# A change to a kernel

A Trainium2 kernel in Tile. Each change is traced through the code before it is run; then its result is given, and at the end why.

## The inputs

From the reference program:

~~~python
D_MODEL = 1024
BATCH = 1
SEQ = 512
DEPTH = 2
N_MIXERS = 2
N_ATTN_LAYERS = (DEPTH + 1) // 2
N_RWKV_LAYERS = DEPTH // 2
DA_HEADS = 8
DA_HEAD_DIM = D_MODEL // (2 * DA_HEADS)
DA_QBLOCK = 128
RMS_EPS = 1e-5
RW_HEAD = 64
RW_HEADS = D_MODEL // RW_HEAD
RW_DECAY_LORA = max(32, int(round(1.8 * D_MODEL ** 0.5 / 32)) * 32)
RW_AAA_LORA = max(32, int(round(1.8 * D_MODEL ** 0.5 / 32)) * 32)
RW_MV_LORA = max(32, int(round(1.3 * D_MODEL ** 0.5 / 32)) * 32)
RW_GATE_LORA = max(32, int(round(0.6 * D_MODEL ** 0.8 / 32)) * 32)
RW_GN_EPS = 64e-5
MOE_GROUPS = 4
MOE_EPG = 8
MOE_EXPERTS = MOE_GROUPS * MOE_EPG
MOE_TOPK = 2
MOE_HIDDEN = D_MODEL // 2
MOE_BLOCK = 128
DEEPNORM_ALPHA = (2 * DEPTH) ** 0.25
DEEPNORM_BETA = (8 * DEPTH) ** -0.25
LN_EPS = 1e-5
kernel_name = 'hybrid_diffattn_rwkv7_hmoe_deepnorm'
~~~

The reference program's inputs, by name, type and shape:

~~~text
x: float32 [1, 512, 1024]
ln1_g: float32 [2, 1024]
ln1_b: float32 [2, 1024]
ln2_g: float32 [2, 1024]
ln2_b: float32 [2, 1024]
attn_w_qkv: float32 [1, 1024, 3072]
attn_w_o: float32 [1, 1024, 1024]
attn_lambda: float32 [1, 4, 64]
attn_subln_g: float32 [1, 128]
rw_mu: float32 [1, 6, 1024]
rw_w_rkv: float32 [1, 3, 1024, 1024]
rw_w_o: float32 [1, 1024, 1024]
rw_w0: float32 [1, 1024]
rw_w1: float32 [1, 1024, 64]
rw_w2: float32 [1, 64, 1024]
rw_a0: float32 [1, 1024]
rw_a1: float32 [1, 1024, 64]
rw_a2: float32 [1, 64, 1024]
rw_g1: float32 [1, 1024, 160]
rw_g2: float32 [1, 160, 1024]
rw_k_k: float32 [1, 1024]
rw_k_a: float32 [1, 1024]
rw_r_k: float32 [1, 16, 64]
rw_lnx_g: float32 [1, 1024]
rw_lnx_b: float32 [1, 1024]
rw_v0: float32 [0, 1024]
rw_v1: float32 [0, 1024, 32]
rw_v2: float32 [0, 32, 1024]
moe_rg_w: float32 [2, 1024, 4]
moe_rg_b: float32 [2, 4]
moe_re_w: float32 [2, 1024, 32]
moe_re_b: float32 [2, 32]
moe_w_gu: float32 [2, 32, 1024, 1024]
moe_w_down: float32 [2, 32, 512, 1024]
~~~

## The kernel

This version passes the check below. Parts that the changes do not touch are left out, as marked.

~~~python
import collections
import math
from contextlib import ExitStack
import concourse.bass as bass
import concourse.tile as tile
from concourse import mybir
from concourse.bass_types import dram_disjoint_views
from concourse.masks import make_identity
F32 = mybir.dt.float32
BF16 = mybir.dt.bfloat16
F32R = mybir.dt.float32r
I32 = mybir.dt.int32
# ... lines 13 to 17 left out
DRAM = bass.MemoryType.DRAM
P = 128
D = 1024
T = 512
NT = T // P
# ... lines 23 to 27 left out
G = 4
# ... lines 29 to 35 left out
NCH = T // C
# ... lines 37 to 46 left out
class Pace:
    def __init__(self, nc):
        self.nc = nc
        self.queue = None
        self.slot, self.turn = {}, {}
        self.columns = {}
        self.heat, self.trail, self.grace, self.late = None, collections.deque(), 0.0, {}
        self.free, self.wrote, self.used, self.bank_used, self.opened = {}, {}, {}, {}, {}
        for nm in ("tensor", "vector", "scalar", "gpsimd", "sync"):
            setattr(self, nm, _Queue(self, nm))
# ... lines 57 to 69 left out
        self.slot[t.name] = (key, 0)
# ... lines 71 to 73 left out
    def bank(self):
        yield "wait", lambda: self.spare
        n = min(self.spare, key=lambda n: max(self.bank_used.get(self.all_banks[n].name, {"": 0.0}).values()))
        self.spare.remove(n)
        return self.all_banks[n]
    def two_banks(self):
        yield "wait", lambda: len(self.spare) > 1
        a = yield from self.bank()
        b = yield from self.bank()
        return [a, b]
    def drop(self, bank):
        self.spare.append(next(n for n, t in enumerate(self.all_banks) if t is bank))
# ... lines 86 to 112 left out
    def cost(self, eng, op, out, ins):
# ... lines 114 to 120 left out
        if eng == "scalar":
            return 0.05 + n * 0.00083 + (0.1 if op != "copy" and len(ins) > 1 or op == "mul" else 0)
# ... lines 123 to 127 left out
    def add(self, eng, op, args, kw):
        aps = [v for v in list(args) + list(kw.values()) if isinstance(v, bass.AP) or hasattr(v, "base_partition")]
        out, ins = aps[0], aps[1:]
        if eng == "tensor":
            out = out if isinstance(out, bass.AP) else out[:]
            first = out.offset // out.ap[0][0] if out.ap[0][0] else 0
            n = out.ap[0][1]
            size = [h for h, c in enumerate((0, C)) if first < c + C and first + n > c]
        else:
            size = math.prod((out if isinstance(out, bass.AP) else out[:]).shape) * 4 / 360e3 if eng == "sync" else 0
        self.queue.append((eng, op, args, kw, self.place(out), [self.place(v) for v in ins],
                           self.cost(eng, op, out, ins), size))
# ... lines 140 to 175 left out
    def issue(self, item):
# ... lines 177 to 191 left out
        done = self.free[eng] = t + cost
# ... lines 193 to 201 left out
        drop = lambda d, k, b: [e for e in d.get(k, ()) if e[0] & ~b]
# ... lines 203 to 205 left out
        self.wrote[key] = drop(self.wrote, key, bits) + [(bits, done, eng)]
        self.used[key] = drop(self.used, key, bits)
        for k, b in ins:
            self.used[k] = drop(self.used, k, b) + [(b, done, eng)]
    def run(self, streams, limits):
        came = {s: set() for s in limits}
        left = {s: set() for s in limits}
        live = self.live = [[n, g, [], None] for n, g in enumerate(streams)]
        while live:
# ... lines 215 to 240 left out
            if ready:
                at = [(self.start(st[2][0]), st) for st in ready]
                at = [(u + self.late.get(st[0], 0.0), st) for u, st in at]
# ... lines 244 to 251 left out
class Kernel:
    def __init__(self, ctx, tc, a, out):
        self.ctx, self.tc, self.nc, self.a, self.out = ctx, tc, tc.nc, a, out
    def psum_tile(self, pool, shape, tag, name, bufs=None, dt=F32):
        kw = {} if bufs is None else {"bufs": bufs}
        return pool.tile(shape, dt, tag=tag, name=name, **kw)
    def consts(self):
# ... lines 259 to 274 left out
        self.before = cp.tile([P, P], BF16, name="before")
        nc.vector.tensor_scalar(self.before, jp, 0.0, None, op0=ALU.is_gt)
# ... lines 277 to 291 left out
        self.dram = self.ctx.enter_context(tc.tile_pool(name="dram", bufs=1, space=DRAM))
# ... lines 293 to 296 left out
    def rsqrt_steps(self, nc, new, y, x, shape, tag, bufs=2):
# ... lines 298 to 319 left out
    def ln_factors(self, pool, st, eps, root=None):
        nc = self.nc
        col = lambda nm, n=1, dt=F32: pool.tile([P, n], dt, tag="ln" + nm, name="ln" + nm)
# ... lines 323 to 348 left out
    def ln_cols(self, src, z, f, g, b, out, lo, hi, aside):
        nc = self.nc
        mean, y, nb = f
        runs = [(src[h][:, max(lo - 512 * h, 0):min(hi - 512 * h, 512)],
                 slice(max(lo, 512 * h), min(hi, 512 * h + 512)))
# ... lines 354 to 369 left out
    def attention(self, X, xs):
        nc, tc, a = self.nc, self.tc, self.a
        with ExitStack() as s, ExitStack() as left, ExitStack() as ts, ExitStack() as sp:
            pool = lambda st, name, bufs=1, **kw: st.enter_context(
                tc.tile_pool(name=name, bufs=bufs, reuse_waits="tile", **kw))
# ... lines 375 to 385 left out
            r.pool, r.s, r.left, r.ts, r.xs = pool, s, left, ts, xs
            bp = pool(sp, "at_ps", space=PSUM)
            r.banks = [bp.tile([P, 512], F32, name=f"bank{n}") for n in range(7)]
# ... lines 389 to 395 left out
            ts.close()
# ... lines 397 to 401 left out
    def attention_streams(self, x):
        nc, tc, a, r = self.nc, self.tc, self.a, self.r
        done, LASTQ = set(), 2
        after = lambda *flags: ("wait", lambda: all(f in done for f in flags))
        halves = (slice(0, C), slice(C, P))
# ... lines 407 to 413 left out
        new = lambda shape, tag, bufs=1, dt=F32: nc.tile(pools[where[tag]], shape, dt, tag, bufs)
        keep = r.pool(r.left, "at_o")
        O = [keep.tile([P, KC, T], F32R, name=nm) for nm in ("Oh", "Ol")]
        r.ps, r.hs = ExitStack(), ExitStack()
        pools["proj"] = r.pool(r.ps, "at_p")
        X = [pools["proj"].tile([P, KC, T], F32R, name=nm) for nm in ("xh", "xl")]
        for t in O + X:
            nc.watch(t, t.name)
        def front():
# ... lines 423 to 434 left out
            sub, ls, nlam = (one.tile([P, n], F32, name=nm) for nm, n in (("sub", 1), ("ls", 2), ("nlam", 1)))
# ... lines 436 to 449 left out
        def turned():
            for i in range(NT):
                for h in range(2):
                    b = yield from nc.bank()
                    pt = b.rearrange("p (k c) -> p k c", c=P)
                    for k in range(4):
                        nc.tensor.transpose(pt[:, k], x[:, i, (4 * h + k) * P:(4 * h + k + 1) * P], self.ident)
                    ks, ts = slice(4 * h, 4 * h + 4), slice(i * P, (i + 1) * P)
                    self.split(pt, X[0][:, ks, ts], X[1][:, ks, ts])
                    yield
                    nc.drop(b)
# ... lines 461 to 485 left out
        def values():
            yield after("turned")
            for hf in range(2):
                banks = []
                for i in range(NT):
                    b = yield from nc.bank()
# ... lines 492 to 502 left out
                for i in range(NT):
                    (nc.scalar.copy if i % 2 else nc.vector.tensor_copy)(r.V[:, i, hf * 512:(hf + 1) * 512], banks[i])
                    yield
                    nc.drop(banks[i])
            done.add("values")
        def products():
            yield after("turned")
            for n, (j, h, g) in enumerate(parts):
                if j == "v":
                    continue
                yield after(("split", n))
                wh, wl = ready[n]
                if g == 0:
                    bank = yield from nc.bank()
                for q, (wt, xt) in enumerate(((wh, X[0]), (wl, X[0]), (wh, X[1]))):
                    for k in range(4):
                        nc.tensor.matmul(bank, lhsT=wt[:, k], rhs=xt[:, 4 * g + k], start=g + q + k == 0,
                                         stop=g == 1 and q == 2 and k == 3)
                yield
                done.add(("part", n))
                if g:
                    sums[j, h] = bank
                    done.add(("sum", j, h))
        tiles = {}
        def operands():
            yield after("heads")
            for h in range(DA_HEADS):
                if h >= 2:
                    yield after(*(("soft", h - 2, i) for i in range(NT)))
                Qs, KD, KL = new([P, 2, T], "Qs", 2, F32R), new([P, 2, T], "KD", 2, F32R), new([P, T], "KL", 2, F32R)
                yield after(("sum", 0, h))
                b = sums[0, h]
                for c, p in enumerate(halves):
                    nc.scalar.copy(Qs[p, c], b[p])
# ... lines 537 to 539 left out
                nc.drop(b)
                yield after(("sum", 1, h))
                b = sums[1, h]
                for c, p in enumerate(halves):
                    nc.scalar.copy(KD[p, c], b[p])
# ... lines 545 to 547 left out
                nc.drop(b)
# ... lines 549 to 554 left out
        def head(h, i):
# ... lines 556 to 559 left out
            ts = slice(i * P, n)
            S = yield from nc.two_banks()
            for c, p in enumerate(halves):
                o = S[c][:, 0:n]
                nc.tensor.matmul(o, lhsT=Qs[:, c, ts], rhs=KD[:, c, 0:n], start=True, stop=False)
                nc.tensor.matmul(o, lhsT=Qs[p, c, ts], rhs=KL[p, 0:n], start=False, stop=False)
                nc.tensor.matmul(o[:, i * P:n], lhsT=self.identb, rhs=self.cmask, start=False, stop=True)
            mx, sm = new([P, 2], "mx", 4), new([P, 2], "sm", 4)
            pr = new([P, 2, T], "p", 3)
# ... lines 569 to 574 left out
            for b in S:
                nc.drop(b)
# ... lines 577 to 583 left out
            b = yield from nc.bank()
            for j in range(i + 1):
                nc.tensor.transpose(b[:, j * P:(j + 1) * P], pr[:, 0, j * P:(j + 1) * P], self.ident)
            aT = new([P, T], "aT", 2)
            (nc.scalar.copy if i % 2 else nc.vector.tensor_copy)(aT[:, 0:n], b[:, 0:n])
            yield
            nc.drop(b)
            yield "out", "soft", NT * h + i
            if i == 0:
                yield after("values")
                outs[h] = yield from nc.bank()
# ... lines 595 to 600 left out
        def norm(h):
# ... lines 602 to 611 left out
            nc.drop(outs[h])
            b = yield from nc.bank()
# ... lines 614 to 618 left out
            nc.drop(b)
            done.add(("o", h))
        def space():
# ... lines 622 to 630 left out
            r.op2 = r.pool(r.ts, "at_op2", 2, side="right")
            op = r.pool(r.ts, "at_one", side="right")
            *r.x1T, r.rest = (op.tile([P, D], F32, name=nm) for nm in ("x1Ta", "x1Tb", "rest"))
# ... lines 634 to 657 left out
        def out(hf, i, qs, last):
            cs, ts = slice(hf * 512, (hf + 1) * 512), slice(i * P, (i + 1) * P)
# ... lines 660 to 664 left out
            b = yield from nc.bank()
            for q in qs:
                for k in (2 * q, 2 * q + 1):
                    yield after(("o", k), ("piece", hf, q))
                    wh, wl = (t[:, k % 2] for t in pieces[hf, q])
                    for j, (t, w) in enumerate(((0, wh), (0, wl), (1, wh))):
                        nc.tensor.matmul(b, lhsT=O[t][:, k, ts], rhs=w, start=k == 2 * qs[0] and j == 0,
# ... lines 672 to 679 left out
            nc.drop(b)
            yield "out", stage, n
            done.add(("z" if last else "z0", hf, i))
        def tail(i):
            yield after(("z", 0, i), ("z", 1, i), "gb", "parts")
            yield from self.to_router(i, x, r.gb, done, 768 if i == NT - 1 else 512)
            if i == NT - 1:
                self.give(1)
                yield
# ... lines 689 to 694 left out
        streams += [tail(i) for i in range(NT)]
        streams += [operands(), weights(), products(), space(), out_weights()]
# ... lines 697 to 700 left out
    def to_router(self, i, x, gb, done, cut):
# ... lines 702 to 718 left out
        for end in self.moe_route(i, x, r.x1T[i % len(r.x1T)], r.op2, ps):
# ... lines 720 to 723 left out
            if steps == 3:
                for b in two:
                    nc.drop(b)
# ... lines 727 to 735 left out
        tiles = [pool.tile([P, 2 * D], F32, name=f"ring{self.rings}_{j}") for j in range(n)][::-1]
# ... lines 737 to 768 left out
    def plan_expert(self, e):
        a, li = self.a, self.m.li
        es = slice(e, e + 1) if isinstance(e, int) else bass.ds(e, 1)
# ... lines 772 to 780 left out
    def moe_begin(self, s, side="right"):
        nc, tc, a, m = self.nc, self.tc, self.a, self.m
        li = m.li
        m.tb = s.enter_context(tc.tile_pool(name=f"moe_t{li}", bufs=1, side=side, reuse_waits="tile"))
# ... lines 785 to 808 left out
    def moe_sums(self):
        m, tc = self.m, self.tc
        m.pps = ExitStack()
        pp = m.pps.enter_context(tc.tile_pool(name=f"moe_pp{m.li}", bufs=1, space=PSUM, side="right",
                                            reuse_waits="tile"))
        m.pp = pp.tile([P, NT + 3, E], F32, name="pp")
    def moe_exact(self, i, x1, r, eng):
# ... lines 816 to 818 left out
        nc.scalar.copy(m.part(0, i), x)
        eng.tensor_tensor(r, x, m.part(0, i), op=ALU.subtract)
        yield True
        nc.scalar.copy(m.part(1, i), r)
        nc.gpsimd.tensor_tensor(m.part(2, i), r, m.part(1, i), op=ALU.subtract)
        yield True
    def moe_route(self, i, x1, x1T, wk, ps):
        nc, m = self.nc, self.m
        x1T = x1T.rearrange("p (k c) -> p k c", c=P)
        for h in range(2):
            pt = ps.tile([P, 4, P], F32, tag="rt", name="rt")
            for k in range(4):
                nc.tensor.transpose(pt[:, k], x1[:, i, (4 * h + k) * P:(4 * h + k + 1) * P], self.ident)
            nc.scalar.copy(x1T[:, 4 * h:4 * h + 4], pt)
# ... lines 833 to 838 left out
        nc.scalar.copy(lt, pl[0:NL, 0:P])
# ... lines 840 to 844 left out
        col = lambda nm, n: wk.tile([P, n], F32, tag="rc" + nm, name="rc" + nm)
# ... lines 846 to 874 left out
    def moe_experts(self, x1, kept=()):
        nc, tc, a, m = self.nc, self.tc, self.a, self.m
        li, tb = m.li, m.tb
        yd = self.dram.tile([4 * T, 512], F32, name=f"yd{li}")
# ... lines 879 to 882 left out
        with ExitStack() as s2:
            wk = s2.enter_context(tc.tile_pool(name=f"moe_k{li}", bufs=2, reuse_waits="tile"))
            ps = s2.enter_context(tc.tile_pool(name=f"moe_ps{li}", bufs=2, space=PSUM, reuse_waits="tile"))
# ... lines 886 to 894 left out
            def spread(dst, src):
                for q, copy in enumerate((nc.scalar.copy, nc.vector.tensor_copy)):
                    cs = slice(q * 256, (q + 1) * 256)
                    copy(dst[:, cs].rearrange("p (j c) -> p j c", j=2), src[:, cs].rearrange("p (c j) -> p j c", j=2))
# ... lines 899 to 909 left out
            def turn(xg):
                pt = ps.tile([P, 4, P], F32, tag="pt", name="xgt_ps", bufs=1)
                for f in range(4):
                    nc.tensor.transpose(pt[:, f], xg[:, f * P:(f + 1) * P], self.ident)
                xgT = wk.tile([P, 4, P], F32, tag="xgT", name="xgT")
                nc.scalar.copy(xgT[:, 0:2], pt[:, 0:2])
                nc.vector.tensor_copy(xgT[:, 2:4], pt[:, 2:4])
# ... lines 917 to 936 left out
            def down(hT, w, slots, dst):
                py = ps.tile([P, 512], F32, tag="py", name="py")
# ... lines 939 to 942 left out
                y = late["y"].tile([P, 512], F32, tag="ys", name="y")
                gate, sidx = slots
                nc.vector.tensor_scalar(y, py, gate, None, op0=ALU.mult)
                nc.gpsimd.indirect_dma_start(
                    out=dst, out_offset=bass.IndirectOffsetOnAxis(ap=sidx, axis=0), in_=y, in_offset=None,
                    bounds_check=4 * T - 1, oob_is_err=False)
            late = {}
# ... lines 950 to 956 left out
            with tc.manual_schedule():
# ... lines 958 to 963 left out
                for e in range(E):
# ... lines 965 to 968 left out
                    if e == 0:
                        next(table)
                        late["y"] = s2.enter_context(tc.tile_pool(name=f"moe_y{li}", bufs=3, side="right",
# ... lines 972 to 978 left out
            among = lambda t, ts: any(t is u for u in ts)
# ... lines 980 to 985 left out
            self.overflow(lambda *x: turn(pick(choose(*x))), up, down, yd, wk, late["y"], ps)
        m.yd, m.x1, m.tiles = yd, x1, own[:NT + 1]
        m.pps.close()
    def routes(self):
        nc, tc, m = self.nc, self.tc, self.m
        tb = m.tb
        with tc.tile_pool(name=f"rt{m.li}", bufs=1, side="right", reuse_waits="tile") as one:
# ... lines 993 to 1003 left out
            sg = one.tile([P, NT, G], F32, name="sg")
            nc.vector.tensor_tensor(sg, m.L[:, :, 0:G], m.mx[:, 0].unsqueeze(2).to_broadcast([P, NT, G]),
                                    op=ALU.subtract)
            nc.scalar.activation(sg, sg, AF.Exp)
# ... lines 1008 to 1017 left out
            nc.vector.tensor_reduce(gp, sg, axis=AX.X, op=ALU.add)
# ... lines 1019 to 1032 left out
            pt = m.pp[:, NT + 1:]
            for j in range(2):
                for i in range(NT):
                    nc.tensor.matmul(pt.rearrange("p a e -> p (a e)"), lhsT=Pm[j * NT + i],
                                     rhs=m.VAL[:, j, i].rearrange("p a e -> p (a e)"),
                                     start=j + i == 0, stop=j == 1 and i == NT - 1)
            m.sidx, m.gate = self.tables(tb, one, pt, 2, "t")
            m.ov = tb.tile([P, E], F32, name="ov")
            nc.vector.tensor_scalar(m.ov, cnt, float(2 * C), None, op0=ALU.is_gt)
            for q in range(3, T // C):
# ... lines 1043 to 1050 left out
    def tables(self, tb, one, pt, nb, nm):
        nc = self.nc
        n = nb * C
        ne = pt.shape[2]
        sf = one.tile([P, ne], F32, name="sf" + nm)
        nc.vector.tensor_scalar(sf[:n], pt[:n, 0], BIG_TOK, None, op0=ALU.add)
        gs = one.tile([P, ne], F32, name="gs" + nm)
        nc.vector.tensor_scalar(gs[:n], pt[:n, 1], 1.0 / ALPHA, None, op0=ALU.mult)
        sidx, gate = [], []
        for b in range(nb):
            ix = tb.tile([P, ne], I32, name=f"sidx{nm}{b}")
            gt = tb.tile([P, ne], F32, name=f"gate{nm}{b}")
            r = slice(b * C, (b + 1) * C)
            for hf in range(2):
                o = slice(hf * C, (hf + 1) * C)
                nc.vector.tensor_scalar(ix[o], sf[r], 2.0, float(hf), op0=ALU.mult, op1=ALU.add)
                nc.vector.tensor_copy(gt[o], gs[r])
            sidx.append(ix)
            gate.append(gt)
        return sidx, gate
    def overflow(self, tokens, up, down, yd, wk, yp, ps):
        nc, tc, m = self.nc, self.tc, self.m
        NJ = 2 * T // C
        nov = nc.values_load(m.nov[0:1, 0:1], min_val=0, max_val=NJ)
        with tc.If(nov > 0):
# ... lines 1076 to 1089 left out
            with tc.For_i(0, nov, 1) as j:
# ... lines 1091 to 1111 left out
                pt = ps.tile([C, 2, 1], F32, tag="pt", name="otab", bufs=1)
                for n in range(2 * NT):
                    Pm = wk.tile([P, C], F32, tag="Pm", name="Pm")
                    nc.vector.tensor_scalar(Pm, self.iota_f[:, 0:C], pm[:, n:n + 1], None, op0=ALU.is_equal)
                    nc.tensor.matmul(pt.rearrange("p a e -> p (a e)"), lhsT=Pm, rhs=ve[:, n],
                                     start=n == 0, stop=n == 2 * NT - 1)
                sidx, gate = self.tables(wk, wk, pt, 1, "o")
# ... lines 1119 to 1129 left out
    def combine_streams(self, m, wk, done, out=None):
        nc = self.nc
        yv = m.yd.rearrange("(t r) n -> t (r n)", r=4)
        halves = slice(0, 512), slice(512, D)
# ... lines 1134 to 1172 left out
        def end(i):
            yield ("wait", lambda: all(("cols", i, v) in done for v in (False, True)))
            for b in m.zs[2 * i:2 * i + 2]:
                if any(b is t for t in nc.all_banks):
                    nc.drop(b)
# ... lines 1178 to 1196 left out
    def eight_banks(self, s):
# ... lines 1198 to 1201 left out
        return [banks.tile([P, 512], F32, name=f"bank{n}") for n in range(7)] + [more.tile([P, 512], F32, name="bank7")]
    def rwkv_consts(self, pool, early):
        nc, tc = self.nc, self.tc
        keep = lambda shape, name: pool.tile(shape, F32, name=name)
        with tc.tile_pool(name="rk_c", bufs=1) as tp:
# ... lines 1207 to 1244 left out
            for q in range(2):
                cq = slice(q * C, (q + 1) * C)
                nc.vector.tensor_tensor(r.cen[:, cq], self.ident[:, cq],
                                        r.cen[:, P + q:P + q + 1].to_broadcast([P, C]), op=ALU.subtract)
            self.rst = early.tile([P, T], F32, name="rst")
# ... lines 1250 to 1259 left out
    def split(self, raw, hi, lo, eng=None):
        nc = self.nc
        nc.scalar.copy(hi, raw)
        (eng or nc.vector).tensor_tensor(lo, raw, hi.bitcast(F32), op=ALU.subtract)
    def rwkv(self, x, xs):
        nc, tc, a = self.nc, self.tc, self.a
        with ExitStack() as s, ExitStack() as left, ExitStack() as sp:
            pool = lambda st, name, bufs=1, **kw: st.enter_context(
                tc.tile_pool(name=name, bufs=bufs, reuse_waits="tile", **kw))
# ... lines 1269 to 1271 left out
            r.QR, r.RS = ([four.tile([P, 2 * D], F32, name=f"{nm}{n}") for n in range(2)] for nm in ("QR", "RS"))
# ... lines 1273 to 1279 left out
            r.sg = mid.tile([P, T], F32, name="sg")
            r.sg2 = mid.tile([32, T], F32, name="sg2")
# ... lines 1282 to 1285 left out
            r.xa = [[r.vp.tile([P, T], F32R, name=f"xa{q}{k}") for k in range(KC)] for q in range(2)]
# ... lines 1287 to 1290 left out
                r.banks, r.after = before.zs[0:7], before
                r.cb = pool(xs, "cb", NT)
            else:
                r.banks = self.eight_banks(sp)[0:7]
                self.eighth.close()
                self.moe_sums()
            with tc.manual_schedule():
                self.nc = Pace(nc)
                self.nc.heat = self.ident
                self.rwkv_streams(x, xs)
                self.nc = nc
            sp.close()
            self.places.append(r.scratch)
            self.fill()
            self.moe_experts(r.x)
            with ExitStack() as banks:
                with tc.manual_schedule():
                    self.combine_start(self.eight_banks(banks))
                self.combine(self.out[0])
                self.eighth.close()
        self.places.clear()
    def rwkv_streams(self, x, xs):
        nc, tc, a, r = self.nc, self.tc, self.a, self.r
        cv, hv, xa = r.cv, r.hv, r.xa
        for t in r.QR + r.RS:
            nc.watch(t, t.name)
        nc.banks(r.banks)
        nc.watch(x, "x")
        halves = (slice(0, C), slice(C, P))
        NB, NS, LEAD = 3, 2, 3
        done = set()
        after = lambda *flags: ("wait", lambda: all(f in done for f in flags))
        pools = {}
        where = {}
        for pl, tags in ((r.vp, "wraw wh wl vt vo"), ("A", "kc rc kk wr w2h w2l nn lw th lam ep rn rnT kn_t kn_h kn_s kn_y "
                                                      "QRO BO kr tl"), (r.ep, "xm xl"),
                         ("B", "BK N nb NL ZW prod ZC F W"), ("late", "BKt Z MV vc X S T0 T1 y y2 vr rs gn_t gn_h gn_s gn_y "
                                                              "bm gt g2a g2b ln"), ("x", "yg")):
            where.update(dict.fromkeys(tags.split(), pl))
        def new(shape, tag, bufs=1, dt=F32):
            pl = where[tag]
            return nc.tile(pools[pl] if isinstance(pl, str) else pl, shape, dt, tag, bufs)
        dram = lambda shape, name: self.dram.tile(shape, F32, name=name)
        kd = [dram([P, T], f"kd{c}") for c in range(KC)]
        qd, bd, vd = ([dram([P, NT, 4, w], f"{nm}{g}") for g in range(2)] for nm, w in
                      (("qd", 4 * C), ("bd", 4 * C), ("vd", P)))
# ... lines 1337 to 1342 stand in the diff
        v8 = lambda t: t.rearrange("p (n t) -> p n t", t=C)
        bc = lambda t: t.unsqueeze(1).to_broadcast([P, NCH, C])
        def front():
            rows = r.ep.tile([96, P], F32, name="rows")
            nc.sync.dma_start(rows[0:48], a["rw_mu"][0].rearrange("n (c p) -> (n c) p", p=P))
            for j, nm in enumerate(("rw_w0", "rw_a0", "rw_k_k", "rw_k_a")):
                nc.sync.dma_start(rows[48 + 8 * j:56 + 8 * j], a[nm].rearrange("n (c p) -> (n c) p", p=P))
            nc.sync.dma_start(rows[80:88], a["rw_r_k"][0].rearrange("(c h) n -> c (h n)", h=2))
            nc.sync.dma_start(rows[88:96], a["rw_lnx_b"].rearrange("n (c p) -> (n c) p", p=P))
            b = yield from nc.bank()
            nc.tensor.transpose(b[:, 0:96], rows, self.ident[:96, :96])
            nc.vector.tensor_copy(cv.rearrange("p a c -> p (a c)"), b[:, 0:96])
            nc.vector.tensor_scalar(hv[:, 0], cv[:, 6], 0.5, None, op0=ALU.mult)
            nc.vector.tensor_scalar(hv[:, 1], cv[:, 7], 0.5, None, op0=ALU.mult)
            nc.vector.tensor_scalar(hv[:, 2], cv[:, 9], 0.5, None, op0=ALU.mult)
            nc.vector.tensor_scalar(hv[:, 3], hv[:, 2], -1.0, 1.0, op0=ALU.mult, op1=ALU.add)
            nc.vector.tensor_scalar(hv[:, 4], cv[:, 8], -1.0, None, op0=ALU.mult)
            yield
            nc.drop(b)
            done.add("cv")
            r.w1, r.a1 = (r.ep.tile([P, KC, C], F32, name=nm) for nm in ("w1", "a1"))
            nc.sync.dma_start(r.w1, a["rw_w1"][0].rearrange("(k p) n -> p k n", p=P))
            nc.sync.dma_start(r.a1, a["rw_a1"][0].rearrange("(k p) n -> p k n", p=P))
            r.g1 = r.ep.tile([P, KC, 160], F32, name="g1")
            nc.sync.dma_start(r.g1, a["rw_g1"][0].rearrange("(k p) n -> p k n", p=P))
            yield
        def turned():
            for i in range(NT):
                if r.after:
                    yield after(("x", i))
                for h in range(4):
                    b = yield from nc.bank()
                    pt = b.rearrange("p (k o c) -> p k o c", k=2, o=2)
                    for k in range(2):
                        nc.tensor.matmul(b[:, k * 2 * P:(k + 1) * 2 * P],
                                         lhsT=x[:, i, (2 * h + k) * P:(2 * h + k + 1) * P], rhs=self.turn,
                                         start=True, stop=True)
                    ks = slice(2 * (h % 2), 2 * (h % 2) + 2)
                    t, d = qf[h // 2][:, ks], sf[h // 2][:, ks]
                    lo, hi = i * P, (i + 1) * P
                    nc.scalar.copy(t[:, :, lo:hi], pt[:, :, 0])
                    nc.scalar.copy(d[:, :, lo:hi], pt[:, :, 1])
                    if i:
                        nc.vector.tensor_tensor(d[:, :, lo:lo + 1], t[:, :, lo - 1:lo], t[:, :, lo:lo + 1],
                                                op=ALU.subtract)
                    yield
                    nc.drop(b)
# ... lines 1390 to 1398 left out
            sets[0] = [[pools["A"].tile([P, T], F32R, name=f"xb{q}{k}") for k in range(KC)] for q in range(2)]
            done.add("turned")
        def mix(n, k, tag, bufs):
            t = new([P, T], tag, bufs)
# ... lines 1403 to 1437 left out
        def products(*js):
            for n, (j, b, g) in enumerate(parts):
                if j not in js:
                    continue
                yield after(("split", n), ("mix", j, 4 * g + 3))
                wh, wl = ready[n]
                if g == 0:
                    bank = yield from nc.bank()
                for q, (wt, xt) in enumerate(((wh, sets[j][0]), (wl, sets[j][0]), (wh, sets[j][1]))):
                    for k in range(4):
                        nc.tensor.matmul(bank, lhsT=wt[:, k], rhs=xt[4 * g + k], start=g + q + k == 0,
                                         stop=g == 1 and q == 2 and k == 3)
                yield
                done.add(("part", n))
                if g:
                    sums[j, b] = bank
                    done.add(("sum", j, b))
        def keep_k():
            for c in range(KC):
                yield after(("sum", 1, c))
                t = new([P, T], "kr", 1)
                nc.scalar.copy(t, sums[1, c])
                yield
                nc.drop(sums[1, c])
# ... lines 1462 to 1465 left out
        def keep_r():
            for c in range(KC):
# ... lines 1468 to 1470 left out
                rcs[c] = new([P, T], "rc", 2)
                nc.scalar.copy(rcs[c], sums[0, c])
                yield
                nc.drop(sums[0, c])
                done.add(("r", c))
        def keep_v():
            for c in range(KC):
                yield after(("sum", 2, c))
                vt = new([P, T], "vt", 1)
                nc.scalar.copy(vt, sums[2, c])
                yield
                nc.drop(sums[2, c])
                vo = new([P, NT, P], "vo", 1)
                for h in range(2):
                    b = yield from nc.bank()
                    pt = b[:, 0:2 * (P + 2)].rearrange("p (i d) -> p i d", i=2)
                    for i in range(2):
                        ts = slice((2 * h + i) * P, (2 * h + i + 1) * P)
                        nc.tensor.matmul(pt[:, i], lhsT=vt[:, ts], rhs=r.cen, start=True, stop=True)
                    nc.scalar.copy(vo[:, 2 * h:2 * h + 2], pt[:, :, 0:P])
                    nc.scalar.copy(r.vm[:, 2 * h:2 * h + 2, 2 * c:2 * c + 2], pt[:, :, P:P + 2])
                    yield
                    nc.drop(b)
                nc.sync.dma_start(vv[c // 4][c % 4][:, :, c % 4], vo)
                yield
            done.add("values")
        def lowrank():
            yield after("cv", ("xT", 0))
            pwa = yield from nc.bank()
            pg = yield from nc.bank()
            pg2 = yield from nc.bank()
# ... lines 1502 to 1515 left out
            r.sw = pools["A"].tile([P, T], F32R, name="sw")
            r.sa = pools["A"].tile([P, T], F32R, name="sa")
            for q, st in enumerate((r.sw, r.sa)):
                t = new([C, T], "tl", 1)
                nc.scalar.activation(t, pwa[q * C:(q + 1) * C], AF.Copy if q else AF.Tanh)
                nc.scalar.copy(st[0:C], t)
                nc.vector.tensor_tensor(st[C:P], t, st[0:C].bitcast(F32), op=ALU.subtract)
                yield
            for t, p in ((r.sg, pg), (r.sg2, pg2[0:32])):
# ... lines 1525 to 1527 left out
            for b in (pwa, pg, pg2):
                nc.drop(b)
# ... lines 1530 to 1534 left out
        def prep(c):
            cs, g, p = slice(c * P, (c + 1) * P), c // 4, c % 4
            yield "in", "prep", c
            yield after(("k", c))
            kc = new([P, T], "kc", 2)
# ... lines 1540 to 1543 left out
            for j, nm in enumerate(("rw_w2", "rw_a2")):
                for h in halves:
                    nc.sync.dma_start(wr[h, j], a[nm][0][:, cs])
            kk = new([P, T], "kk", 2)
            nc.scalar.activation(kk, kc, AF.Square, scale=cv[:, 8, c:c + 1])
            b = yield from nc.bank()
# ... lines 1550 to 1554 left out
            nc.drop(b)
            wh = new([P, 2, P], "w2h", 1, F32R)
            wl = new([P, 2, P], "w2l", 1, F32R)
            nc.scalar.copy(wh, wr)
            nc.vector.tensor_tensor(wl, wr, wh.bitcast(F32), op=ALU.subtract)
            def low_rank(j, st):
                b = yield from nc.bank()
# ... lines 1562 to 1564 left out
            lw = new([P, T], "lw", 2)
# ... lines 1566 to 1569 left out
            nc.drop(b)
            th = new([P, T], "th", 2)
            b = yield from low_rank(1, r.sa)
            nc.scalar.activation(th, b, AF.Tanh, bias=hv[:, 1, c:c + 1], scale=0.5)
            lam = new([P, T], "lam", 2)
            nc.vector.tensor_tensor_scan(lam, self.rst, lw, 0.0, op0=ALU.mult, op1=ALU.add)
            yield
            nc.drop(b)
# ... lines 1578 to 1589 left out
            b = yield from nc.bank()
            nc.tensor.transpose(b[0:NT * 2, 0:P], rn, self.ident)
            rnT = new([NT * 2, P], "rnT", 2)
            nc.scalar.copy(rnT, b[0:NT * 2, 0:P])
            yield
            nc.drop(b)
            pr = yield from nc.bank()
# ... lines 1597 to 1603 left out
            nc.drop(pr)
# ... lines 1605 to 1619 left out
            b = yield from nc.bank()
# ... lines 1621 to 1623 left out
            nc.drop(b)
            yield "out", "prep", c
            done.add(("prep", c))
        def space():
# ... lines 1628 to 1637 left out
            r.scratch, *more = r.first = [one.tile([P, 2 * D], F32, name=nm) for nm in ("scratch", "first", "QR2", "QR3", "wo")]
# ... lines 1639 to 1654 left out
            pools["late"] = nc.opens(r.pool(r.left, "rk_l", side="right"))
            yield
            done.add("late")
# ... lines 1658 to 1676 left out
        def unit(i, g):
# ... lines 1678 to 1695 left out
            for m in range(2):
                ns = slice(4 * m, 4 * m + 4)
                for q in range(2):
                    b = yield from nc.bank()
# ... lines 1700 to 1706 left out
                    nc.scalar.copy(N[h, ns], pq[h, :, 0])
# ... lines 1708 to 1712 left out
                    nc.drop(b)
            yield "out", "prod", u
            nb = new([P, NCH, 16], "nb")
            for k in range(4):
                o, c = slice(32 * k, 32 * k + 32), 32 * (k % 2)
# ... lines 1718 to 1720 left out
            nds[u] = dram([16, 2 * 4, NCH * 16], f"nd{u}")
# ... lines 1722 to 1725 left out
            if u >= 2:
                yield after("late")
# ... lines 1728 to 1733 left out
            else:
                BKt, Z = (new([P, NCH, 2, C], nm, NS) for nm in ("BKt", "Z"))
            for m in range(2):
                b = yield from nc.bank()
                pt = b.rearrange("p (n c) -> p n c", c=P)
                for o in range(4):
                    nc.tensor.transpose(pt[:, o], BK[:, 4 * m + o].rearrange("p a t -> p (a t)"), self.ident)
                ns = slice(4 * m, 4 * m + 4)
                nc.scalar.copy(BKt[:, ns].rearrange("p n q t -> p n (q t)"), pt)
                yield
                nc.drop(b)
# ... lines 1745 to 1754 left out
            b = yield from nc.bank()
            pp = b.rearrange("p (n t) -> p n t", t=C)
            def product(l, rh, rows=slice(0, C), cols=slice(0, C)):
# ... lines 1758 to 1761 left out
            part = lambda q, rows: slice(q * C + rows.start, q * C + rows.stop)
# ... lines 1763 to 1769 left out
            for q, h in enumerate(halves):
                nc.scalar.copy(W[h, :, q], pp[h])
            yield
            product(both(A1), own(Z))
            for q, h in enumerate(halves):
                nc.scalar.copy(Z[h, :, q], pp[h])
            yield
            lo, hi = slice(0, C // 2), slice(C // 2, C)
# ... lines 1778 to 1784 left out
            for q in range(2):
                nc.scalar.copy(Z[part(q, lo), :, q, hi], pp[part(q, lo), :, hi])
            yield
            nc.drop(b)
# ... lines 1789 to 1793 left out
            yield after("late", "values")
# ... lines 1795 to 1797 left out
            for q in range(2):
                for o in range(2):
                    nc.scalar.copy(MV[halves[1 - q], o::2, q], vc[halves[o], :, q * C:(q + 1) * C])
            yield
            yield "in", "chain", u
            py = yield from nc.bank()
            b = yield from nc.bank()
            py8 = py.rearrange("p (n t) -> p n t", t=C)
            pc = b.rearrange("p (a c t) -> p a c t", a=2, t=C)
            for o in range(2):
                S = new([P, 4, C], "S", 3)
                if u < 2 and o == 0:
                    nc.gpsimd.memset(MV[0:C, 0::2, 0], 0.0)
                    nc.gpsimd.memset(MV[C:P, 0::2, 1], 0.0)
                    nc.gpsimd.memset(S, 0.0)
                else:
                    n0 = 2 * i + o - 1
                    ec = r.eC[:, 4 * g:4 * g + 4, n0:n0 + 1].to_broadcast([P, 4, C])
                    for q, h in enumerate(halves):
                        nc.vector.tensor_tensor(MV[h, o::2, q], state[g][h], ec[h], op=ALU.mult)
                    nc.gpsimd.tensor_tensor(S, state[g], ec, op=ALU.mult)
                yield
                for c in range(4):
                    for q in range(2):
                        nc.tensor.matmul(pc[halves[q], 0, c], lhsT=QR[:, q, 2 * c + o, 0], rhs=MV[:, 2 * c + o, q],
                                         start=True, stop=True)
                X = new([P, 4, C], "X", 2)
                nc.scalar.copy(X, pc[:, 0])
                yield
                for c in range(4):
                    for q, h in enumerate(halves):
                        nc.tensor.matmul(pc[h, 1, c], lhsT=Z[:, 2 * c + o, q], rhs=X[:, c], start=True, stop=True)
                for q, h in enumerate(halves):
                    nc.scalar.copy(MV[h, o::2, q], pc[h, 1])
                yield
                if u < 6 or o == 0:
                    for c in range(4):
                        for q in range(2):
                            nc.tensor.matmul(pc[halves[q], 0, c], lhsT=BKt[:, 2 * c + o, q], rhs=MV[:, 2 * c + o, q],
                                             start=True, stop=True)
                    state[g] = new([P, 4, C], f"T{g}", 2)
                    nc.vector.tensor_tensor(state[g], pc[:, 0], S, op=ALU.add)
                for c in range(4):
                    n = 2 * c + o
                    for q in range(2):
                        nc.tensor.matmul(py8[halves[1 - q], n], lhsT=QR[:, q, n, 1], rhs=S[:, c], start=True, stop=False)
                    for q in range(2):
                        nc.tensor.matmul(py8[halves[1 - q], n], lhsT=RS[:, n, q], rhs=MV[:, n, q],
                                         start=False, stop=True)
                yield
            nc.drop(b)
            if u == 1:
                self.places.append(r.first[1])
                self.fill()
# ... lines 1852 to 1860 stand in the diff
            for q in range(2):
                for o in range(2):
                    nc.scalar.copy(y[halves[o], :, q], py8[halves[1 - q], o::2])
            yield
            nc.drop(py)
            for stage in ("chain", "qr", "state", "mv"):
                yield "out", stage, u
            flat = lambda t: t.rearrange("p c q t -> p (c q) t")
            nc.scalar.activation(y2, y, AF.Square)
            vr = new([P, 8], "vr")
            nc.vector.tensor_reduce(vr, flat(y2), axis=AX.X, op=ALU.add)
            nc.vector.tensor_scalar(vr, vr, 1.0 / C, GN_EPS, op0=ALU.mult, op1=ALU.add)
            bon = r.bon[:, 4 * g:4 * g + 4, i]
            bm = new([P, 4, 2], "bm")
            nc.vector.tensor_tensor(bm, bon, r.vm[:, i, 8 * g:8 * g + 8].rearrange("p (c q) -> p c q", q=2), op=ALU.mult)
            wide = lambda v: v.unsqueeze(3).to_broadcast([P, 4, 2, C])
            nc.gpsimd.tensor_tensor(y2, vc.rearrange("p c (q t) -> p c q t", q=2), wide(bon), op=ALU.mult)
            nc.gpsimd.tensor_tensor(y2, y2, wide(bm), op=ALU.add)
            rs = new([P, 8], "rs")
            yield from self.rsqrt_steps(nc, new, rs, vr, [P, 8], "gn", 1)
            nc.vector.tensor_tensor(flat(y), flat(y), rs.unsqueeze(2).to_broadcast([P, 8, C]), op=ALU.mult)
            yi = y.rearrange("p c q t -> p c (q t)")
            nc.vector.tensor_tensor(yi, yi, ln, op=ALU.mult)
            nc.vector.tensor_tensor(y, y, y2, op=ALU.add)
            yield
# ... lines 1886 to 1897 stand in the diff
                yield after(("wo", (u - 3) // 2))
            yg = ygs[u] = new([P, 4, P], "yg", 3)
            for c in range(4):
                nc.vector.scalar_tensor_tensor(yg[:, c], pt[:, c], cv[:, 11, 4 * g + c:4 * g + c + 1], gt[:, c],
                                               op0=ALU.add, op1=ALU.mult)
            yield
# ... lines 1904 to 1909 stand in the diff
            yield "in", "inverse", i
            NL = new([P, 16, 16], "NL")
            for g in range(2):
                yield after(("nd", 2 * i + g))
                nc.sync.dma_start(NL[g * C:(g + 1) * C], nds[2 * i + g].rearrange("s b (n t) -> (b n) s t", t=16))
                yield
            ZW = new([P, 16, 2, 16], "ZW")
            nc.scalar.copy(ZW[:, :, 0], self.eye16)
            yield
            prod = new([P, 15 * 15], "prod")
            for t in range(1, 16):
                pv = prod[:, :t * t].rearrange("p (j s) -> p j s", s=t)
                nc.vector.tensor_tensor(pv, ZW[:, 0:t, 0, 0:t],
                                        NL[:, 0:t, t].unsqueeze(1).to_broadcast([P, t, t]), op=ALU.mult)
                nc.vector.tensor_reduce(ZW[:, 0:t, 0, t], pv, axis=AX.X, op=ALU.add)
                yield
            nc.scalar.copy(ZW[:, :, 1], ZW[:, :, 0].rearrange("p a b -> p b a"))
            yield
            if i >= 2:
                yield after(("spread", 2 * i - 4), ("spread", 2 * i - 3))
            for g in range(2):
                zd = dram([NCH, 2 * 4, 512], f"zd{2 * i + g}")
                nc.sync.dma_start(zd.rearrange("n b w -> b n w"), ZW[g * C:(g + 1) * C].rearrange("p s z t -> p (s z t)"))
                ZC = zcs[2 * i + g] = new([P, NCH, 2, 16], "ZC", 4)
                nc.sync.dma_start(ZC.rearrange("p n z t -> p n (z t)"), zd.rearrange("n b (s z) -> (b s) n z", z=32))
                yield
                done.add(("zc", 2 * i + g))
            yield "out", "inverse", i
        def tail(i):
            yield after("B", *[("gb", i - 1)] * (i > 0))
            x = r.x
            bs = []
            for g in range(2):
                yield after(("yg", 2 * i + g))
                for h in range(2):
                    if g == 0:
                        b = yield from nc.bank()
                        bs.append(b)
                    yield ("wait", lambda: self.loaded)
                    w = self.take(1)[0]
                    for c in range(4):
                        nc.tensor.matmul(bs[h], lhsT=ygs[2 * i + g][:, c], rhs=w[:, c], start=g + c == 0, stop=g + c == 4)
                    yield
                    self.give_back(w)
                    yield
            for h in range(2):
                hs = slice(h * 512, h * 512 + 512)
                nc.vector.scalar_tensor_tensor(x[:, i, hs], x[:, i, hs], ALPHA, bs[h], op0=ALU.mult, op1=ALU.add)
                yield
                nc.drop(bs[h])
            done.add(("wo", i))
            yield ("wait", lambda: self.loaded)
            gb = self.take(1)[0]
            done.add(("gb", i))
            yield from self.to_router(i, x, gb, done, 768 if i == NT - 1 else 640)
            self.give_back(gb)
            yield
        def exact(i):
            yield after("parts", ("x1T", i))
            yield from self.exact_streams(i, r.x)
        streams = []
        if r.after:
            nc.spare = []
# ... lines 1973 to 1979 stand in the diff
        for n, st in enumerate(streams):
            if st.__name__ == "unit":
                nc.late[n] = -0.07 + 0.03 * (tiles["unit"] // 2)
                tiles["unit"] += 1
            elif st.__name__ == "tail":
                nc.late[n] = 0.3
        streams += [exact(i) for i in range(NT)] + [ring()]
        nc.run(streams, dict(prep=2, low=1, prod=2, bk=NB, nn=4, qr=4, merge=1, spread=2, state=NS, chain=2, mv=2, vc=2, fin=1, inverse=1, norm=1, route=1, exact=1))
    def plan_out(self):
        a, w = self.a, self.a["rw_w_o"][0]
        for i in range(NT):
            for g in range(2):
                for h in range(2):
                    self.plan(w[g * 512:(g + 1) * 512, h * 512:(h + 1) * 512].rearrange("(k p) n -> p k n", p=P), 4)
            self.plan([a["ln1_g"][1:2], a["ln1_b"][1:2]], 2)
    def run(self, upto=2, frm=0):
        nc, tc = self.nc, self.tc
        self.consts()
        ov = self.out[0].rearrange("(i p) d -> p i d", p=P)
        def store(x):
            for i in range(NT):
                nc.sync.dma_start(ov[:, i], x[:, i])
        with ExitStack() as xs:
            x = xs.enter_context(tc.tile_pool(name="xs", bufs=1, reuse_waits="tile")).tile([P, NT, D], F32, name="x")
            for n, part in enumerate((self.attention, self.rwkv)):
                if n == frm and frm:
                    for i in range(NT):
                        nc.sync.dma_start(x[:, i], self.a["x"][0].rearrange("(i p) d -> p i d", p=P)[:, i])
                if n >= frm:
                    part(x, xs)
                if n + 1 == upto:
                    break
            if upto < 2:
                self.combine()
                self.eighth.close()
                self.banks.close()
                store(x)
_INS = ['x', 'ln1_g', 'ln1_b', 'ln2_g', 'ln2_b', 'attn_w_qkv', 'attn_w_o', 'attn_lambda', 'attn_subln_g',
        'rw_mu', 'rw_w_rkv', 'rw_w_o', 'rw_w0', 'rw_w1', 'rw_w2', 'rw_a0', 'rw_a1', 'rw_a2', 'rw_g1', 'rw_g2',
        'rw_k_k', 'rw_k_a', 'rw_r_k', 'rw_lnx_g', 'rw_lnx_b',
        'moe_rg_w', 'moe_rg_b', 'moe_re_w', 'moe_re_b', 'moe_w_gu', 'moe_w_down']
def body(nc, tc, aps, upto=2, frm=0):
    with ExitStack() as ctx:
        Kernel(ctx, tc, aps, aps["out"]).run(upto, frm)
def kernel(**inputs):
# ... lines 2025 to 2034 left out
    aps["out"] = nc.dram_tensor("out_0_dram", (1, T, D), F32, kind="ExternalOutput").ap()
# ... lines 2036 to 2039 left out
~~~

## The check

Each version is built for the chip and then run in the instruction-level simulator with its race detector on. The run must end, and the outputs must be finite and agree with the reference within bounds. A version can fail by a data race, a semaphore race, a deadlock, NaN or inf, wrong values, a read of memory that it has not written, or a refusal by the build. The simulator fills memory that was never written with NaN and refuses most reads of bytes that still belong to an earlier tile. Tile gives a tile its slot at its first write; tiles of one tag take their slots in the order in which the code first writes them, while other ready work may be reordered; a deadlock over slots is found when the kernel is built.

## Change 1, to the kernel above

~~~diff
--- before.py
+++ after.py
@@ -1337,6 +1337,7 @@
         parts_of = lambda ts: [dram_disjoint_views(t[:], 3) + [t[:]] for t in ts]
         qv, bv, vv = parts_of(qd), parts_of(bd), parts_of(vd)
         xd = [dram([P, D], f"xd{i}") for i in range(NT)]
+        gd = [dram([P, NT, 4, P], f"gd{g}") for g in range(2)]
         qf, sf = ([t.rearrange("p (k t) -> p k t", t=T) for t in ts] for ts in (r.QR, r.RS))
         xT, xx = ([ts[k // 4][:, k % 4] for k in range(KC)] for ts in (qf, sf))
         sets = {1: xa, 2: xa}
@@ -1852,9 +1853,9 @@
             done.add(("chain", u))
             yield "in", "fin", u
             gs = slice(g * 512, (g + 1) * 512)
-            g2a, g2b, ln = (new([n, 4, P], nm) for nm, n in (("g2a", P), ("g2b", 32), ("ln", P)))
-            for t, w in ((g2a, a["rw_g2"][0][0:P, gs]), (g2b, a["rw_g2"][0][P:160, gs])):
-                nc.sync.dma_start(t.rearrange("p c d -> p (c d)"), w)
+            yield after(("gates", 0), ("gates", 1))
+            gt, ln = new([P, 4, P], "g2a"), new([P, 4, P], "ln")
+            nc.sync.dma_start(gt, gd[g][:, i])
             w = a["rw_lnx_g"][0:1, gs]
             nc.sync.dma_start(ln.rearrange("p c d -> p (c d)"), bass.AP(tensor=w.tensor, offset=w.offset, ap=[[0, P], [1, 512]]))
             y, y2 = (new([P, 4, 2, C], nm, 1) for nm in ("y", "y2"))
@@ -1886,12 +1887,6 @@
             yield "out", "vc", u
             b = yield from nc.bank()
             pt = b.rearrange("p (c t) -> p c t", t=P)
-            ts = slice(i * P, (i + 1) * P)
-            for c in range(4):
-                nc.tensor.matmul(pt[:, c], lhsT=g2a[:, c], rhs=r.sg[:, ts], start=True, stop=False)
-                nc.tensor.matmul(pt[:, c], lhsT=g2b[:, c], rhs=r.sg2[:, ts], start=False, stop=True)
-            gt = new([P, 4, P], "gt", 1)
-            nc.scalar.copy(gt, pt)
             for c in range(4):
                 nc.tensor.transpose(pt[:, c], yi[:, c], self.ident)
             if u >= 3:
@@ -1904,6 +1899,25 @@
             nc.drop(b)
             yield "out", "fin", u
             done.add(("yg", u))
+        def gates():
+            yield after("late")
+            for g in range(2):
+                gs = slice(g * 512, (g + 1) * 512)
+                g2a, g2b = (new([n, 4, P], nm) for nm, n in (("g2a", P), ("g2b", 32)))
+                for t, w in ((g2a, a["rw_g2"][0][0:P, gs]), (g2b, a["rw_g2"][0][P:160, gs])):
+                    nc.sync.dma_start(t.rearrange("p c d -> p (c d)"), w)
+                yield
+                for c in range(4):
+                    b = yield from nc.bank()
+                    nc.tensor.matmul(b, lhsT=g2a[:, c], rhs=r.sg, start=True, stop=False)
+                    nc.tensor.matmul(b, lhsT=g2b[:, c], rhs=r.sg2, start=False, stop=True)
+                    gt = new([P, T], "gt", 1)
+                    nc.scalar.copy(gt, b)
+                    yield
+                    nc.drop(b)
+                    nc.sync.dma_start(gd[g][:, :, c], gt.rearrange("p (i t) -> p i t", t=P))
+                    yield
+                done.add(("gates", g))
         nds, zcs, ygs, state = {}, {}, {}, {}
         def inverse(i):
             yield after(("nd", 2 * i))
@@ -1973,7 +1987,7 @@
             streams = self.combine_streams(r.after, r.cb, done)
         streams += [weights(), front(), turned(), lowrank()] + [prep(c) for c in range(KC)]
         streams += [keep_k(), keep_r(), mixing(1, 0, 2), products(1, 0), space(), unit(0, 0), unit(0, 1), inverse(0),
-                    keep_v(), products(2), tail(0)]
+                    keep_v(), products(2), gates(), tail(0)]
         for i in range(1, NT):
             streams += [unit(i, 0), unit(i, 1), inverse(i), tail(i)]
         tiles = collections.Counter()
~~~

### Trace

1. Hunks in order.
- Hunk 1 adds `gd`, two DRAM tiles of [128, 4, 4, 128] F32, 1 MiB each.
- Hunk 2, in `unit`: the per-unit loads of `g2a` and `g2b` go. A wait on both `gates` flags arrives, and `gt` now lives under tag `g2a` and is loaded from `gd[g][:, i]`.
- Hunk 3 removes eight matmuls into `pt`, the old tile of tag `gt`, and the scalar copy.
- Hunk 4 adds stream `gates()`: tags `g2a`, `g2b`, `gt`, one PSUM bank at a time, reads of `r.sg` and `r.sg2`, and writes of `gd`.
- Hunk 5 puts `gates()` between `products(2)` and `tail(0)`.

2. Indices and values. The old form for unit (i, g) gives `pt[:, c] = g2a[:, c].T @ sg[:, i*128:(i+1)*128]` plus the `g2b` term. The new form computes all 512 columns for one c. The store `gd[g][:, :, c]` takes `gt.rearrange("p (i t) -> p i t", t=P)`, so element (p, i, c, t) holds column 128i+t. For g=0, c=0 the slices i=0..3 take columns 0, 128, 256 and 384 onwards; for g=1, c=3 the weight columns are 896..1023. The read `gd[g][:, i]` has shape [128, 4, 128] indexed (p, c, t), exactly what `gt[:, c]` needs in `scalar_tensor_tensor`. Old and new accumulate the same two terms in the same order. Values match.

3. Matmul legality. `b` is [128, 512] F32, 2048 bytes, one whole bank. `g2a[:, c]` is [128, 128] with `r.sg` [128, 512]; `g2b[:, c]` is [32, 128] with `r.sg2` [32, 512], both starting at partition 0. The first matmul has `start=True` and covers 512 columns on 128 partitions; the second has `start=False` and covers the same region. The Trainium skill's PSUM page says the first clears the bank's written-bits and the next accumulates where they are set, so no stale column enters. F32 operands match the old call. ScalarE may read PSUM, and the DMA moves only SBUF and DRAM bytes.

4. Are `r.sg` and `r.sg2` written before `gates` reads them? `lowrank` writes them after `r.sw` and `r.sa`. `gates` waits for `"late"`, set in `space()`, whose earlier lines are left out. Pool "A" holds `r.sw`, `r.sa` and the prep tags, and every `prep(c)` reads `r.sa`. Whether `space()` waits for all preps before `"late"` is not printed. The name and the right-side opening suggest a region freed by earlier work, but no printed line settles it. This point remains the weakest; no printed line shows an early read either.

5. Tag `g2a` with one slot. Allocation order is gates g=0, gates g=1, then one per unit. The g=1 tile is first written after the g=0 matmuls have been issued, since each c ends in a `yield`. A unit allocates only after `yield after(("gates", 0), ("gates", 1))`, when all eight matmul pairs have been issued. Could two units hold it together? `fin=1` admits one; unit 0 reads `gt` in its last vector work, yields, then gives `"out", "fin", u`. Unit 1 then takes the slot. The chain through unit 7 is the same, so no slot cycle forms.

6. Tags `gt` and `g2b`. `gt` is written by the copy for c=0, read by its DMA, and a `yield` issues that DMA before the copy for c=1. The second tile waits on a reader already issued. `g2b` is used only in `gates`, twice, in order. All shapes remain 2 KiB per partition (`g2a`, `g2b`, `gt`, `ln`), so "late" does not grow.

7. DRAM hazard. Queue placement alone would not protect store then load: the Trainium skill's DMA page says that a later DMA is not ordered behind an earlier one's write. Here stores and loads name the same tile `gd[g]`, not one of the `dram_disjoint_views`. Tile therefore tracks the read after the write and inserts the completion wait. The flag is set after the last store's `yield`, so the stores precede the load in traced order: four for `gd[0]`, four for `gd[1]`. For (i=2, g=1) all of [:, 2, 0..3] has been written. No unwritten byte is read.

8. Can the new wait deadlock over banks? A unit waiting inside "fin" holds `py`, while chain's `b` has been dropped. With `chain=2`, a second unit can hold `py` and `b`, so waiting units account for at most three of seven banks. `products(2)` has finished by then for any unit in chain, since `"values"` is required. `tail(0)` takes its banks only after `("yg", 0)`, later than the gates. Streams of the product phase drop each bank after a plain `yield`. Bank supply remains for `gates`.

9. Does `gates` itself hold a bank while waiting on a flag? It takes `b`, queues two matmuls and a copy, yields and drops. No flag lies between. So its bank returns and cannot close a new cycle. Its one flag is `"late"`, which does not depend on any unit's "fin" as far as printed: chain already needs `after("late", "values")` before "fin" is reached.

10. Removed lines. The old `nc.scalar.copy(gt, pt)` had to precede the transposes into `pt`. With the matmuls gone, `b` is a fresh bank whose first writers are the transposes of `yi`. `ts` was used only by the removed matmuls among printed lines; lines 1895 to 1902 of the old file continue with `pt`, `gt` and `yi`. `yi` is complete after the vector operations and `yield`.

11. Scheduler bookkeeping. `gates` yields no "in" or "out", so `limits` needs no entry. The `late` table looks only at names `unit` and `tail`. Tuple flags `("gates", g)` collide with no printed flag.

12. Weighing. The riskiest new access is the load of `gd[g][:, i]`; the tracked tile and the flags wait close it. The one open matter is whether `"late"` implies a finished `lowrank`, which is likely from the pool order but unprinted. The forecast is a pass, the alternative being a read of unwritten `sg`.

Verdict before the run: it passes the check (chance of passing: 82 in 100).

### Result

The version passed the check.

## Why change 1 passed

A near version deadlocked:

~~~text
DeadlockException: Deadlock detected!
Tile g2a_11717 (needed by I-11739, InstDMACopy from kernel.py::182) is waiting for a slot of tag 'g2a' (without tag= or offset=, a tile's tag is its name) of pool 'rk_l' (bufs=1); all of that tag's slots are held by g2a_11715.
If the tiles on a line above must be live at the same time, raise bufs= for their tag or give some of them another tag.
  line 2050, in kernel: with tile.TileContext(nc) as tc:
~~~

From that version to this one:

~~~diff
--- before.py
+++ after.py
@@ -1854,5 +1854,5 @@
             yield "in", "fin", u
             gs = slice(g * 512, (g + 1) * 512)
-            yield after(("gates", g))
+            yield after(("gates", 0), ("gates", 1))
             gt, ln = new([P, 4, P], "g2a"), new([P, 4, P], "ln")
             nc.sync.dma_start(gt, gd[g][:, i])
~~~

The easiest place to break is tag `g2a`, one slot of pool `rk_l`, now shared by the weight tiles in `gates()` and by each unit's `gt`. The line `yield after(("gates", 0), ("gates", 1))` keeps it right. No unit creates or loads its `gt` until both weight tiles have had their four matmul pairs issued. After that, `fin=1` passes the slot from unit to unit, because `"out", "fin", u` comes after the last read of `gt`.

The near version waited only for `("gates", g)`. A unit with g = 0 could then queue its load once `gates()` had finished its first half, before the matmuls of the second half had been issued. Its message names two tiles of `g2a`, `bufs=1`, and a waiting `InstDMACopy`. It does not say which tile is the unit's. Either way the circle likely closes through the sync queue. A blocked unit load stands before the `gd` stores that free `gt` for later copies, and so holds back the remaining matmuls. Or a blocked weight load stands before the `ln` load that the unit needs to finish. That the slot is single comes from the message; the rest is inferred from the code, in which most of `Pace` is left out.

The values agree: `gt.rearrange("p (i t) -> p i t", t=P)` stored at `gd[g][:, :, c]` returns column 128i+t through `gd[g][:, i]`. Loads follow the flags, and store and load name the same tracked tile.

On a chip. No chip run of this version is shown, and a pass in the simulator leaves that open.

The trace in hindsight. Step 5 decided it: it gives the order gates 0, gates 1, then units, and ties it to the wait on both flags. The near version's deadlock confirms that this wait is needed.

Step 8 is false where it says "Streams of the product phase drop each bank after a plain `yield`". `products` takes `bank` at g = 0 and holds it across `yield after(("split", n), ("mix", j, 4 * g + 3))` at g = 1; the finished sum is dropped later by a `keep_` stream. The three banks counted for waiting units stand.

Step 4 left open whether `"late"` implies a finished `lowrank`, because most of `space()` is left out. The pass settles this for the simulated run only. Step 12's "likely from the pool order" was a guess.

To carry over. When one stream's tiles are put under a single-slot tag that other streams also use, and `tc.manual_schedule()` fixes each engine's order, raise `bufs=`, give some of them another tag, or check that every later user comes only after the last tile of the first stream has had its final reader issued, not merely once the data it needs is ready.
